# A change to a kernel

A Trainium2 kernel in Tile. Each change is traced through the code before it is run; then its result is given, and at the end why.

## The inputs

From the reference program:

~~~python
D_MODEL = 1024
BATCH = 1
SEQ = 512
DEPTH = 2
GRID_W = 64
CTX_LEN = 256
N_HEADS = 8
N_KV_HEADS = 2
HEAD_DIM = 64
Q_GROUP = N_HEADS // N_KV_HEADS
WINDOW = 128
ATTN_BLOCK = 128
ROPE_THETA = 10000.0
D_SSM = D_MODEL // 2
SSM_GROUP = 16
N_SSM_GROUPS = D_SSM // SSM_GROUP
SSM_STATE = 64
N_EXPERT_GROUPS = 4
EXPERTS_PER_GROUP = 8
N_EXPERTS = N_EXPERT_GROUPS * EXPERTS_PER_GROUP
TOP_K = 2
D_EXPERT = D_MODEL // 2
MOE_BLOCK = 128
Q_W = N_HEADS * HEAD_DIM
KV_W = N_KV_HEADS * HEAD_DIM
D_IN = Q_W + 2 * KV_W + D_SSM + 2 * D_MODEL
EPS = 1e-6
NEG_INF = -1e30
F32 = jnp.float32
kernel_name = 'hybrid_s5_swa_hmoe_prefix'
_drawn_inputs = setup_inputs
def setup_inputs(seed: int = 0) -> dict:
    key = jax.random.key(seed)
    ks = iter(jax.random.split(key, 40))
    nrm = lambda shape: jax.random.normal(next(ks), shape, F32)
    L2 = (DEPTH, 2, N_SSM_GROUPS)
    return {
        'x': nrm((BATCH, SEQ, D_MODEL)),
        'c': nrm((BATCH, D_MODEL)),
        'ctx': nrm((BATCH, CTX_LEN, D_MODEL)),
        'c_ctx': nrm((D_MODEL,)),
        'w_mod': nrm((DEPTH, D_MODEL, 6 * D_MODEL)) * (0.5 * D_MODEL ** -0.5),
        'b_mod': nrm((DEPTH, 6 * D_MODEL)) * 0.01,
        'g_norm1': 1.0 + 0.01 * nrm((DEPTH, D_MODEL)),
        'g_norm2': 1.0 + 0.01 * nrm((DEPTH, D_MODEL)),
        'w_in': nrm((DEPTH, D_MODEL, D_IN)) * D_MODEL ** -0.5,
        'attn_sink': 0.1 * nrm((DEPTH, N_HEADS)),
        'ssm_lam_re': -0.5 + 0.01 * nrm(L2 + (SSM_STATE,)),
        'ssm_lam_im': jnp.pi * jnp.arange(SSM_STATE, dtype=F32) + 0.01 * nrm(L2 + (SSM_STATE,)),
        'ssm_log_dt': jax.random.uniform(next(ks), L2, F32, minval=math.log(1e-3), maxval=math.log(1e-1)),
        'ssm_b_re': nrm(L2 + (SSM_STATE, SSM_GROUP)) * (2 * SSM_GROUP) ** -0.5,
        'ssm_b_im': nrm(L2 + (SSM_STATE, SSM_GROUP)) * (2 * SSM_GROUP) ** -0.5,
        'ssm_c_re': nrm(L2 + (SSM_GROUP, SSM_STATE)) * SSM_STATE ** -0.5,
        'ssm_c_im': nrm(L2 + (SSM_GROUP, SSM_STATE)) * SSM_STATE ** -0.5,
        'ssm_d': nrm((DEPTH, D_SSM)),
        'w_glu': nrm((DEPTH, D_SSM, D_SSM)) * D_SSM ** -0.5,
        'w_br_attn': nrm((DEPTH, Q_W, D_MODEL)) * Q_W ** -0.5,
        'w_br_ssm': nrm((DEPTH, D_SSM, D_MODEL)) * D_SSM ** -0.5,
        'w_out': nrm((DEPTH, D_MODEL, D_MODEL)) * D_MODEL ** -0.5,
        'w_router_group': nrm((DEPTH, D_MODEL, N_EXPERT_GROUPS)) * D_MODEL ** -0.5,
        'w_router_expert': nrm((DEPTH, D_MODEL, N_EXPERTS)) * D_MODEL ** -0.5,
        'w_exp_gate': nrm((DEPTH, N_EXPERTS, D_MODEL, D_EXPERT)) * D_MODEL ** -0.5,
        'w_exp_up': nrm((DEPTH, N_EXPERTS, D_MODEL, D_EXPERT)) * D_MODEL ** -0.5,
        'w_exp_down': nrm((DEPTH, N_EXPERTS, D_EXPERT, D_MODEL)) * D_EXPERT ** -0.5,
        'g_final': 1.0 + 0.01 * nrm((D_MODEL,)),
    }
def setup_inputs(seed=0):
    import zlib
    import numpy as np
    out = dict(_drawn_inputs(seed))
    spreads = {}
    factors = {'b_mod': 3.569,
     'g_norm1': 8.0,
     'g_norm2': 4.457,
     'attn_sink': 8.0,
     'ssm_lam_re': 8.0,
     'ssm_lam_im': 3.062,
     'ssm_log_dt': 3.433,
     'ssm_b_re': 3.676,
     'ssm_b_im': 3.594,
     'ssm_c_re': 3.769,
     'ssm_c_im': 4.125,
     'g_final': 6.238}
    for name, (base, spread) in spreads.items():
        noise = np.random.default_rng([zlib.crc32(name.encode()), seed]).standard_normal(out[name].shape)
        drawn = base * np.exp(spread * noise) if base else spread * noise
        out[name] = __import__('jax').numpy.asarray(drawn.astype(out[name].dtype))
    for name, factor in factors.items():
        out[name] = (out[name] * factor).astype(out[name].dtype)
    return out
~~~

## The kernel

This version passes the check below. Parts that the changes do not touch are left out, as marked.

~~~python
import math
from contextlib import ExitStack
import concourse.bass as bass
import concourse.tile as tile
from concourse import mybir
from concourse.bass import ds
F32 = mybir.dt.float32
F32R = mybir.dt.float32r
BF = mybir.dt.bfloat16
I32 = mybir.dt.int32
AF = mybir.ActivationFunctionType
OP = mybir.AluOpType
AX = mybir.AxisListType
ET = mybir.EngineType
D = 1024
S_LAT = 512
S_CTX = 256
NT = 6
DEPTH = 2
DIN = 3328
E_N = 32
DE = 512
CAP = 64
NB_MAX = 24
TWO_PI = 2.0 * math.pi
MAGIC = 12582912.0
EPS = 1e-6
C_ID = 0
C_J = 128
C_M01 = 256
C_EM = 384
C_EA = 401
C_R8 = 418
C_I64 = 426
C_EB = 490
C_TOK = 522
C_I24 = 538
C_ID16 = 562
C_K = 578
C_LT = 578
C_MP = 706
C_MN = 834
C_N = 962
O_U, O_K, O_V, O_Q, O_GS, O_GA = 0, 512, 640, 768, 1280, 2304
# ... lines 45 to 76 left out
def rope_table(np):
    f = 10000.0 ** (-np.arange(16, dtype=np.float64) / 16)
    t = np.arange(S_LAT)
    o = np.zeros((2, 2, 2, 2, 16, S_LAT), np.float32)
    for rc, pos in enumerate((t // 64, t % 64)):
        a = f[:, None] * pos[None, :]
        o[0, :, rc, :] = np.cos(a)
        o[1, :, rc, 0] = -np.sin(a)
        o[1, :, rc, 1] = np.sin(a)
    return o.reshape(2, 128, S_LAT).transpose(1, 0, 2)
def dap(ap, off, dims):
    return bass.AP(tensor=ap.tensor, offset=ap.offset + off, ap=[list(x) for x in dims])
N_MAIN, N_MT, N_MW, N_TEMP, N_LOW, N_FB = 24, 8, 6, 8, 7, 4
def weave(*lists):
    items = []
    for n, lst in enumerate(lists):
        for i, f in enumerate(lst):
            items.append(((i + 0.5) / len(lst), n, i, f))
    for _, _, _, f in sorted(items, key=lambda t: t[:3]):
        f()
class K:
    def __init__(self, es, tc, d, dbg=None):
# ... lines 99 to 104 left out
        self.const = ent(tc.tile_pool(name="const", bufs=1))
        self.main = ent(tc.tile_pool(name="main", bufs=1))
        self.temp = ent(tc.tile_pool(name="temp", bufs=N_TEMP))
        self.low = ent(tc.tile_pool(name="low", bufs=N_LOW))
        self.sm = ent(tc.tile_pool(name="sm", bufs=1))
        self.dram = ent(tc.tile_pool(name="scr", bufs=1, space=bass.MemoryType.DRAM))
        self.psum = ent(tc.tile_pool(name="ps", bufs=1, space=bass.MemoryType.PSUM))
    def m4(self, shape, name, dt=F32):
        return self.main.tile(shape, dt, tag="m4", name=name, bufs=N_MAIN)
    def mt(self, shape, name, dt=F32):
        return self.main.tile(shape, dt, tag="mt", name=name, bufs=N_MT)
    def mw(self, shape, name, dt=F32):
        return self.main.tile(shape, dt, tag="mw", name=name, bufs=N_MW)
    def t4(self, shape, name, dt=F32):
        return self.temp.tile(shape, dt, tag="t4", name=name)
    def s2k(self, shape, name, dt=F32):
        return self.low.tile(shape, dt, tag="s2k", name=name)
    def b1(self, name):
        return self.psum.tile([128, 512], F32, tag="b1", name=name, bufs=2)
    def a1(self, name):
        return self.psum.tile([128, 512], F32, tag="a1", name=name, bufs=2)
    def s2(self, name):
        return self.psum.tile([128, 1024], F32, tag="s2", name=name, bufs=2)
    def dma(self, out, in_):
        return self.nc.sync.dma_start(out, in_)
    def st(self, out, in_):
        return self.nc.scalar.dma_start(out, in_)
    def copy(self, out, in_):
        self.flip ^= 1
        if self.flip:
            return self.nc.vector.tensor_copy(out, in_)
        return self.nc.scalar.activation(out, in_, AF.Copy)
    def tap(self, name, ap):
        if name in self.dbg:
            self.nc.sync.dma_start(self.dbg[name], ap)
    def split(self, x, hi, lo, eng=None, scale=1.0):
        self.nc.scalar.activation(hi, x, AF.Copy, scale=scale)
        if scale != 1.0:
            self.nc.vector.scalar_tensor_tensor(lo, x, scale, hi.bitcast(F32), op0=OP.mult, op1=OP.subtract)
        else:
            (eng or self.nc.gpsimd).tensor_sub(lo, x, hi.bitcast(F32))
    def w3(self, src, shape, name, eng=None):
        raw = self.mw(shape, name)
        self.dma(raw, src)
        hi = self.mw(shape, name + "h", F32R)
        lo = self.mw(shape, name + "l", F32R)
        self.split(raw, hi, lo, eng)
        return hi, lo
    def w3h(self, src, name, eng=None):
        raw = self.s2k([128, 4, 128], name)
        self.dma(raw, src)
        w = self.mw([128, 2, 4, 128], name + "s", F32R)
        self.split(raw, w[:, 0], w[:, 1], eng)
        return w[:, 0], w[:, 1]
    def mm3(self, ps, w, x, start, stop):
        (wh, wl), (xh, xl) = w, x
        mm = self.nc.tensor.matmul
        mm(ps, wh, xh, start=start, stop=False)
        mm(ps, wh, xl, start=False, stop=False)
        mm(ps, wl, xh, start=False, stop=stop)
    def setup(self):
        nc, d = self.nc, self.d
        self.cT = self.const.tile([128, 8, 2], F32, name="cT")
        self.dma(self.cT, d["cc"])
        self.c = self.const.tile([128, C_K], F32, name="ctab")
# ... lines 170 to 173 left out
        self.bfc = self.const.tile([128, 4, 128], BF, name="bfc")
# ... lines 175 to 177 left out
        self.onesb = self.const.tile([128, 128], BF, name="onesb")
        nc.vector.memset(self.onesb, 1.0)
        self.cst = self.const.tile([128, 2], F32, name="cst")
        nc.vector.memset(self.cst[:, 0:1], EPS)
        nc.vector.memset(self.cst[:, 1:2], math.pi / 2)
        cs = self.const.tile([128, 8, 2], F32, name="cs")
        nc.scalar.activation(cs, self.cT, AF.Silu)
        self.ccT = self.const.tile([128, 8, 32], F32, name="ccT")
        nc.vector.tensor_copy(self.ccT.rearrange("p k (a r) -> p k a r", r=2),
                              cs[:, :, None, :].to_broadcast([128, 8, 16, 2]))
        self.zer = self.const.tile([128, 8], F32, name="zer")
        nc.vector.memset(self.zer, 0.0)
        self.xo = self.dram.tile([NT * 128, D], F32, name="xo")
    def mod(self, l):
        nc, d = self.nc, self.d
        w = d["w_mod"][l].rearrange("(p k) n -> p k n", k=8)
        md = self.dram.tile([2, 6144], F32, name=f"md{l}")
# ... lines 195 to 211 left out
            def begin(i=i, st=st, p0=p0):
                st["b"] = self.s2k([128, 512], "brow")
                for q in range(4):
                    self.dma(st["b"][32 * q:32 * q + 32],
                             dap(d["b_mod"], l * 6144 + (i * 4 + q) * 512, [[0, 32], [1, 512]]))
                if i != 1:
                    st["g"] = self.s2k([128, 512], "grow")
                    for q in range(2):
                        self.dma(st["g"][p0 + 32 * q:p0 + 32 * q + 32],
                                 dap(d["g_norm1" if i == 0 else "g_norm2"], l * D + q * 512, [[0, 32], [1, 512]]))
            def end(i=i, st=st, p0=p0):
                if "b" not in st:
                    begin(i, st, p0)
                brow, gr = st["b"], st.get("g")
                row = self.s2k([128, 512], "modrow")
                nc.vector.tensor_add(row, st["ps"][:, :512], brow)
                if i != 1:
                    nc.vector.scalar_tensor_tensor(row[p0:p0 + 64], row[p0:p0 + 64], 1.0, gr[p0:p0 + 64],
                                                   op0=OP.add, op1=OP.mult)
                for q in range(4):
                    (nc.gpsimd.dma_start if l == 0 and i == 0 else self.st)(dap(md, (i * 4 + q) * 512, [[6144, 2], [1, 512]]), row[32 * q:32 * q + 2])
            rounds.append(([begin] if l == 0 and i == 0 else []) + [lambda kk=kk, part=part: part(kk) for kk in range(4)] + [end])
        return rounds, md
    def vload(self, t, md, r, v, act=False):
        (self.nc.gpsimd.dma_start if act else self.dma)(t, dap(md, r * 6144 + v * D, [[0, 128], [1, D]]))
        return t
    def vrow(self, md, r, v, name, al=None, act=False):
        return self.vload((al or self.m4)([128, D], name), md, r, v, act)
    def rstd(self, xt, st=None):
        nc = self.nc
        st = st if st is not None else self.sm.tile([128, 2], F32, tag="rstd", name="rstd", bufs=4)
        junk = self.s2k([128, D], "junk", BF)
        nc.scalar.activation(junk, xt, AF.Square, accum_out=st[:, 0:1])
        nc.scalar.activation(st[:, 1:2], st[:, 0:1], AF.Sqrt, scale=1.0 / D, bias=self.cst[:, 0:1])
        nc.vector.reciprocal(st[:, 1:2], st[:, 1:2])
        return st[:, 1:2]
    def norm_mod(self, xt, out, G, SH, rs=None, eng=None):
        nc = self.nc
        nc.vector.scalar_tensor_tensor(out, xt, self.rstd(xt) if rs is None else rs, G, op0=OP.mult, op1=OP.mult)
        (eng or nc.vector).tensor_add(out, out, SH)
    def alloc_hT(self):
        self.hl = [[self.m4([128, 2, 512], "hTl" + "hl"[i], F32R) for _ in range(4)] for i in range(2)]
        self.hc = [[self.m4([128, 4, 256], "hTc" + "hl"[i], F32R) for _ in range(2)] for i in range(2)]
    def norm1_tile(self, T, xt, rows, rs=None, h=None, eng=None):
        nc = self.nc
        if h is None:
            h = self.t4([128, D], "h1")
        self.norm_mod(xt, h, *rows[T < 2], rs, eng)
        for hf in range(2):
            ps = self.a1("ph1")
# ... lines 262 to 274 left out
    def xl(self, k):
        return self.hl[0][k // 2][:, k % 2], self.hl[1][k // 2][:, k % 2]
    def xc(self, k):
        return self.hc[0][k // 4][:, k % 4], self.hc[1][k // 4][:, k % 4]
    def win(self, l, c0, name, eng=None):
        return self.w3(self.d["w_in"][l].rearrange("(k p) n -> p k n", p=128)[:, :, c0:c0 + 128], [128, 8, 128], name,
                       eng=eng)
    def gemm(self, w, lat=True, ctx=True, name="pg"):
        wh, wl = w
        pl = pc = None
        if lat:
            pl = self.b1(name + "l")
            for k in range(8):
                self.mm3(pl, (wh[:, k], wl[:, k]), self.xl(k), k == 0, k == 7)
        if ctx:
            pc = self.b1(name + "c")
            for k in range(8):
                self.mm3(pc[:, :256], (wh[:, k], wl[:, k]), self.xc(k), k == 0, k == 7)
        return pl, pc
    def u_tile(self, l, m):
        nc = self.nc
        pl, pc = self.gemm(self.win(l, O_U + m * 128, "wu"), name="pu")
        ut = self.t4([128, 8, 128], "ut")
        nc.vector.tensor_copy(ut[:, :, 32:96], pl.rearrange("p (c s) -> p s c", s=8))
        cv = pc[:, :256].rearrange("p (c s) -> p s c", s=8)
        nc.scalar.activation(ut[:, :, 0:32], cv, AF.Copy)
        nc.scalar.activation(ut[:, :, 96:128], cv, AF.Copy)
        for s in range(8):
            self.dma(dap(self.ud, s * 16 * 4096 + m * 8 * 128, [[128, 8], [4096, 16], [1, 128]]), ut[:, s])
    def rope(self, out, ps):
        nc = self.nc
        raw = self.s2k([128, 512], "rraw")
        nc.scalar.activation(raw, ps, AF.Copy)
        sw = self.s2k([128, 512], "rsw")
        nc.vector.stream_shuffle(sw, raw, [(i + 16) % 32 for i in range(32)])
        nc.gpsimd.tensor_mul(sw, sw, self.rt[:, 1])
        nc.vector.tensor_mul(out, ps, self.rt[:, 0])
        nc.vector.tensor_add(out, out, sw)
    def k_tile(self, l):
        pl, pc = self.gemm(self.win(l, O_K, "wk"), name="pk")
        self.kT = self.m4([128, 768], "kT")
        self.copy(self.kT[:, :256], pc[:, :256])
        self.rope(self.kT[:, 256:], pl)
    def v_tile(self, l):
        nc = self.nc
        pl, pc = self.gemm(self.win(l, O_V, "wv"), name="pv")
        vT = self.t4([128, 768], "vT")
        self.copy(vT[:, :256], pc[:, :256])
        self.copy(vT[:, 256:], pl)
        self.v = self.m4([128, NT, 128], "v")
        for t0, n in ((0, 2), (2, 4)):
            ps = self.a1("pvt")
            for t in range(n):
                nc.tensor.transpose(ps[:, t * 128:t * 128 + 128], vT[:, (t0 + t) * 128:(t0 + t + 1) * 128], self.ident)
            self.copy(self.v[:, t0:t0 + n], ps[:, :n * 128].rearrange("p (t e) -> p t e", t=n))
    def q_tile(self, l, g, ctx_out):
        if g % 2 == 0:
            self.ql.append(self.m4([128, 2, 512], "qTl"))
        pl, pc = self.gemm(self.win(l, O_Q + g * 128, "wq"), ctx=ctx_out, name="pq")
        if ctx_out:
            self.copy(self.qc[:, g], pc[:, :256])
        self.rope(self.ql[g // 2][:, g % 2], pl)
    def attn_prep(self, l, ctx_out):
        nc = self.nc
        sink = self.sm.tile([128, 8], F32, tag="sink", name="sink")
        self.dma(sink, dap(self.d["attn_sink"], l * 8, [[0, 128], [1, 8]]))
        self.nsink = self.sm.tile([128, 8], F32, tag="nsink", name="nsink")
        nc.vector.tensor_scalar(self.nsink, sink, -1.0, None, op0=OP.mult)
    def attn_alloc(self, ctx_out):
        self.al = [self.m4([128, 2, 512], "al") for _ in range(2)]
        self.ac = self.m4([128, 4, 256], "ac") if ctx_out else None
    def attn_part(self, T, gh):
        nc = self.nc
        n = T - 2
        keys = [0, 1]
        if n >= 0:
            keys += [2 + b for b in range(max(n - 1, 0), min(n + 1, 3) + 1)]
        ncol = len(keys) * 128
        runs = []
        i = 0
        while i < len(keys):
            j = i
            while j + 1 < len(keys) and keys[j + 1] == keys[j] + 1 and (j + 1) % 4 != 0:
                j += 1
            runs.append((i, j))
# ... lines 360 to 365 left out
        st = self.sm.tile([128, 5, 2, 2], F32, tag="ast", name="ast", bufs=2)
        P = {}
# ... lines 368 to 400 left out
        for i, kt in enumerate(keys):
# ... lines 402 to 406 left out
            PT = self.s2k([128, 512], "PT")
            self.copy(PT, pt)
            for kv in range(2):
                lo = kv * 64
                nc.tensor.matmul(po[lo:lo + 64, :256], self.v[:, kt, lo:lo + 64], PT[:, kv * 256:kv * 256 + 256],
                                 start=(i == 0), stop=(i == len(keys) - 1))
        pv = po[:, :256].rearrange("p (g q) -> p g q", g=2)
        if n >= 0:
            self.copy(self.al[gh][:, :, n * 128:n * 128 + 128], pv)
        else:
            self.copy(self.ac[:, gh * 2:gh * 2 + 2, T * 128:T * 128 + 128], pv)
    def ssm_prep(self, l, s, par=None):
        nc, d = self.nc, self.d
        V = nc.vector
        sm = self.sm
        tab = self.t4([128, 24, 32], "stab")
        used = []
        def t32(name):
            used.append(name)
            return tab[:, len(used) - 1]
        if par is None:
            par = sm.tile([128, 3, 32], F32, tag="spar", name="spar")
            self.dma(par, d["lam"][l])
        lr, li, ldt = par[:, 0], par[:, 1], par[:, 2]
        Cx = self.m4([128, 2, 32, 16], "sC")
        Bt = self.m4([128, 2, 32, 16], "sB")
        self.dma(Cx, d["bc"][l][:, 0:2])
        self.dma(Bt, d["bc"][l][:, 2:4])
# ... lines 435 to 448 left out
        V.tensor_scalar(r, r, math.pi, -math.pi, op0=OP.min, op1=OP.max)
        rt = t32("srt")
        V.tensor_scalar(rt, r, 1.0 / TWO_PI, None, op0=OP.mult)
        e1, ex, p, msk = t32("se1"), t32("sex"), t32("sp"), sm.tile([128, 32], mybir.dt.uint32, tag="smsk", name="smsk")
        xc = t32("sxc")
# ... lines 454 to 465 left out
        nc.scalar.activation(sh, r, AF.Sin, scale=0.5)
        nc.scalar.activation(s1, r, AF.Sin)
        mag = ex
        V.tensor_scalar(mag, e1, 1.0, None, op0=OP.add)
        V.tensor_mul(sh, sh, sh)
        V.tensor_mul(sh, sh, mag)
        V.scalar_tensor_tensor(nr, sh, -2.0, e1, op0=OP.mult, op1=OP.add)
        V.tensor_mul(ai, mag, s1)
        t1, t2 = t32("st1"), t32("st2")
        V.tensor_mul(t1, lr, lr)
        V.tensor_mul(t2, li, li)
        V.tensor_add(den, t1, t2)
        V.reciprocal(den, den)
        fr, fi = t32("sfr"), t32("sfi")
        V.tensor_mul(t1, nr, lr)
        V.tensor_mul(t2, ai, li)
        V.tensor_add(t1, t1, t2)
        V.tensor_mul(fr, t1, den)
        V.tensor_mul(t1, ai, lr)
        V.tensor_mul(t2, nr, li)
        V.tensor_sub(t1, t1, t2)
        V.tensor_mul(fi, t1, den)
        yield
        pw = self.m4([128, 2, 32, 16], "spw")
        a = self.t4([128, 32, 17], "spa")
        b = self.t4([128, 32, 17], "spb")
        V.tensor_mul(a, rt[:, :, None].to_broadcast([128, 32, 17]),
                     self.c[:, None, C_EA:C_EA + 17].to_broadcast([128, 32, 17]))
        V.tensor_scalar(b, a, MAGIC, MAGIC, op0=OP.add, op1=OP.subtract)
        V.tensor_sub(a, a, b)
        keep = sm.tile([128, 2, 32], F32, tag="skeep", name="skeep")
        tau = keep[:, 0]
        V.tensor_copy(tau, a[:, :, 16])
        sn = self.t4([128, 32, 16], "spsn")
        cn = self.t4([128, 32, 16], "spcn")
        nc.scalar.activation(sn, a[:, :, :16], AF.Sin, scale=TWO_PI)
        V.scalar_tensor_tensor(b[:, :, :16], a[:, :, :16], -1.0, a[:, :, :16], op0=OP.mult, op1=OP.max)
        nc.scalar.activation(cn, b[:, :, :16], AF.Sin, scale=-TWO_PI, bias=self.cst[:, 1:2])
        V.tensor_mul(a, lrd[:, :, None].to_broadcast([128, 32, 17]),
                     self.c[:, None, C_EM:C_EM + 17].to_broadcast([128, 32, 17]))
        nc.scalar.activation(b, a, AF.Exp)
        rho = keep[:, 1]
        V.tensor_copy(rho, b[:, :, 16])
        V.tensor_mul(pw[:, 0], b[:, :, :16], cn)
        V.tensor_mul(pw[:, 1], b[:, :, :16], sn)
        yield
        tm = self.t4([128, 2, 32, 16], "stm")
        frb = fr[:, :, None].to_broadcast([128, 32, 16])
        fib = fi[:, :, None].to_broadcast([128, 32, 16])
        V.tensor_mul(tm[:, 0], Bt[:, 0], fib)
        V.tensor_mul(tm[:, 1], Bt[:, 1], fib)
        V.tensor_mul(Bt[:, 0], Bt[:, 0], frb)
        V.tensor_sub(Bt[:, 0], Bt[:, 0], tm[:, 1])
        V.tensor_mul(Bt[:, 1], Bt[:, 1], frb)
        V.tensor_add(Bt[:, 1], Bt[:, 1], tm[:, 0])
        V.tensor_scalar(Cx[:, 1], Cx[:, 1], -1.0, None, op0=OP.mult)
        dd = sm.tile([128, 8], F32, tag="sdd", name="sdd")
        self.dma(dd, d["ssd"][l])
        kd = self.dram.tile([32, 16, 240], F32, name=f"kd{l}")
        yd = self.dram.tile([128, 32 * 96], F32, name=f"yd{l}")
        kf = self.dram.tile([128, 4096], F32, name=f"kf{l}")
        s.update(tau=tau, rho=rho, pw=pw, BC=(Cx, Bt), dd=dd, kd=kd, kf=kf, yd=yd, mats={}, W={})
    def outer(self, s, dst, g0, o, r, conj, E):
        pw, BC = s["pw"], s["BC"]
        sh = [128, 4, 8, 16]
        def P(ri):
            return pw[:, ri, g0:g0 + 4, o:o + 8, None].to_broadcast(sh)
        def M(ri):
            return BC[r][:, ri, g0:g0 + 4, None, :].to_broadcast(sh)
        fr, fi = (E.tensor_add, E.tensor_sub) if conj else (E.tensor_sub, E.tensor_add)
        t = self.s2k(sh, "cm")
        E.tensor_mul(dst[:, 0], P(0), M(0))
        E.tensor_mul(t, P(1), M(1))
        fr(dst[:, 0], dst[:, 0], t)
        t = self.s2k(sh, "cm")
        E.tensor_mul(dst[:, 1], P(0), M(1))
        E.tensor_mul(t, P(1), M(0))
        fi(dst[:, 1], dst[:, 1], t)
    def ssm_W(self, s, b, E, t4=False):
        W = (self.t4 if t4 else self.mt)([128, 2, 4, 8, 16], "sW")
        self.outer(s, W, b * 4, 0, 1, False, E)
        s["W"][b] = W
    def ssm_mats(self, l, s, b):
        nc = self.nc
        V, G = nc.vector, nc.gpsimd
        g0 = b * 4
        UD = self.m4([128, 2, 4, 128], "UD")
        self.dma(UD[:, 0], dap(self.ud, b * 512, [[4096, 128], [1, 512]]))
        Kf = self.s2k([128, 4, 128], "Kf")
        self.dma(Kf, dap(s["kf"], b * 512, [[4096, 128], [1, 512]]))
        self.ssm_W(s, b, G)
        rot = self.mt([128, 2, 4, 128], "srot")
        a = self.s2k([128, 4, 128], "ra")
        G.tensor_mul(a, s["tau"][:, g0:g0 + 4, None].to_broadcast([128, 4, 128]),
                     self.c[:, None, C_J:C_J + 128].to_broadcast([128, 4, 128]))
# ... lines 561 to 567 left out
        CA = self.mt([128, 2, 4, 8, 16], "sCA")
        self.outer(s, CA, g0, 8, 0, True, V)
        s["mats"][b] = dict(CA=CA, rot=rot, U=UD[:, 0], D0=UD[:, 1], Kf=Kf)
    def ssm_win(self, s, b):
        nc = self.nc
        W = s["W"].pop(b)
        Win = self.mt([128, 2, 4, 128], "sWin")
        for ri in range(2):
            pt = self.a1("pWt")
            for g in range(4):
                nc.tensor.transpose(pt[:, g * 128:g * 128 + 128], W[:, ri, g].rearrange("p s m -> p (s m)"), self.ident)
            self.copy(Win[:, ri], pt.rearrange("p (g c) -> p g c", g=4))
        s["mats"][b]["Win"] = Win
    def ssm_kern(self, l, s, c):
        nc = self.nc
        V = nc.vector
# ... lines 584 to 586 left out
        for dr in range(2):
            r0 = dr * 64
            for gq in range(2):
                W = s["W"][2 * c + gq]
# ... lines 591 to 598 left out
        del s["W"][2 * c], s["W"][2 * c + 1]
        Kt = self.s2k([128, 2, 15, 16], "Kt")
        kf = pk[0][:, :256].rearrange("p (a s m) -> p a s m", a=2, s=8)
        kr = pk[1][:, :256].rearrange("p (a s m) -> p a s m", a=2, s=8)
        V.tensor_copy(Kt[:, :, 0:7], kf[:, :, 0:7])
        nc.scalar.activation(Kt[:, :, 8:15], kr[:, :, 1:8], AF.Copy)
        tk = self.sm.tile([128, 2, 16], F32, tag="tk", name="tk")
# ... lines 606 to 613 left out
    def ssm_kern1(self, l, s, c):
        g0 = c * 8
        kd = s["kd"]
        KT = self.t4([128, 8, 128], "KT")
        for t in range(8):
            self.dma(KT[t * 16:t * 16 + 16], dap(kd, g0 * 3840 + (7 - t) * 16, [[240, 16], [3840, 8], [1, 128]]))
        s["KT"] = KT
    def ssm_kern2(self, l, s, c):
        nc = self.nc
        g0 = c * 8
        KT = s["KT"]
        Kf = self.t4([128, 8, 128], "Kfs")
        for hf in range(2):
            pt = self.a1("pKt")
            for g in range(4):
                nc.tensor.transpose(pt[:, g * 128:g * 128 + 128], KT[:, hf * 4 + g], self.ident)
            self.copy(Kf[:, hf * 4:hf * 4 + 4], pt.rearrange("p (g c) -> p g c", g=4))
        self.st(dap(s["kf"], g0 * 128, [[4096, 128], [1, 1024]]), Kf.rearrange("p g c -> p (g c)"))
    def ssm_pre(self, l, par=None):
        s = {}
        prep = self.ssm_prep(l, s, par)
        out = [[lambda: next(prep, None)] for _ in range(5)]
        for c in range(4):
            out.append([lambda c=c: self.ssm_W(s, 2 * c, self.nc.vector, l),
                        lambda c=c: self.ssm_W(s, 2 * c + 1, self.nc.gpsimd, l),
                        lambda c=c: self.ssm_kern(l, s, c)])
            out.append([lambda c=c: self.ssm_kern1(l, s, c)])
            out.append([lambda c=c: self.ssm_kern2(l, s, c)])
        return s, out
    def ssm_in(self, l, s, b, ctx_out):
        nc = self.nc
        V, G = nc.vector, nc.gpsimd
        ncol = 96 if ctx_out else 64
        m = s["mats"][b]
        U = m["U"]
# ... lines 649 to 653 left out
        pvv = pv.rearrange("p (r c) -> p r c", r=2)
        def rt(ri):
            return m["rot"][:, ri].rearrange("p g c -> p (g c)")
        T1 = self.t4([128, 2, 512], "T1")
        T2 = self.t4([128, 2, 512], "T2")
        V.tensor_mul(T1, pvv, rt(0)[:, None, :].to_broadcast([128, 2, 512]))
        V.tensor_mul(T2, pvv, rt(1)[:, None, :].to_broadcast([128, 2, 512]))
        V.tensor_add(T1[:, 0], T1[:, 0], T2[:, 1])
        V.tensor_sub(T1[:, 1], T1[:, 1], T2[:, 0])
        Z = T1
        ZS = self.t4([128, 2, 512], "ZS")
# ... lines 665 to 674 left out
        def rx(ri):
            return m["rot"][:, None, ri, :, 32:32 + ncol].to_broadcast([128, 2, 4, ncol])
# ... lines 677 to 683 left out
    def ssm_out(self, l, s, b, ctx_out):
# ... lines 685 to 688 left out
        X, U, CA = m["X"], m["U"], m["CA"]
        py = self.a1("py")
# ... lines 691 to 695 left out
        Y = self.s2k([128, 4, ncol], "sY")
# ... lines 697 to 716 left out
    def glu_tile(self, l, s, m, ctx_out):
        nc = self.nc
        if m == 0:
            self.sr = [self.m4([128, 2, 512], "sr") for _ in range(2)]
            if ctx_out:
                self.src = self.m4([128, 4, 256], "src")
        wh, wl = self.w3h(self.d["w_glu"][l].rearrange("(k p) n -> p k n", p=128)[:, :, m * 128:m * 128 + 128], "wglu")
        todo = [(512, lambda k: (s["zl"][0][k // 2][:, k % 2], s["zl"][1][k // 2][:, k % 2]),
                 self.sr[m // 2][:, m % 2])]
        if ctx_out:
            todo.append((256, lambda k: (s["zc"][0][:, k], s["zc"][1][:, k]), self.src[:, m]))
        for n, x, dst in todo:
            ps = self.b1("pglu")
            for k in range(4):
                self.mm3(ps[:, :n], (wh[:, k], wl[:, k]), x(k), k == 0, k == 3)
            sg = self.s2k([128, 512], "sg")
            nc.scalar.activation(sg[:, :n], ps[:, :n], AF.Tanh, scale=0.5)
            zh, zl = x(m)
            nc.gpsimd.tensor_add(dst, zh.bitcast(F32), zl.bitcast(F32))
            nc.vector.scalar_tensor_tensor(dst, sg[:, :n], 1.0, dst, op0=OP.add, op1=OP.mult)
    def halves(self, xl, xc, name, scale):
        out = []
        for x in list(xl) + ([xc] if xc is not None else []):
            hi, lo = self.mt(list(x.shape), name + "h", F32R), self.mt(list(x.shape), name + "l", F32R)
            self.split(x, hi, lo, self.nc.vector, scale)
            out.append((hi, lo))
        return out
    def gate_tile(self, l, m, which, ctx_out, eng=None):
        nc = self.nc
        pl, pc = self.gemm(self.win(l, (O_GS, O_GA)[which] + m * 128, "wg", eng), True, ctx_out, name="pg")
        for ps, n, o in ((pl, 512, 0), (pc, 256, 512)):
            if ps is not None:
                g = self.s2k([128, 512], "gs")
                nc.scalar.activation(g[:, :n], ps[:, :n], AF.Tanh, scale=0.5)
                self.st(self.gd[which][m, :, o:o + n], g[:, :n])
    def br_tile(self, l, m, which, x, ctx_out, eng=None):
        nc, d = self.nc, self.d
        if which == 0 and m == 0:
            self.ml = [self.m4([128, 2, 512], "mgl") for _ in range(4)]
            self.mc = [self.mt([128, 4, 256], "mgc") for _ in range(2)] if ctx_out else None
        bh, bl = self.w3h(d[("w_br_ssm", "w_br_attn")[which]][l].rearrange("(k p) n -> p k n", p=128)
                          [:, :, m * 128:m * 128 + 128], "wbr", eng)
        todo = [(512, 0, lambda k: (x[k // 2][0][:, k % 2], x[k // 2][1][:, k % 2]), self.ml[m // 2][:, m % 2])]
        if ctx_out:
# ... lines 761 to 770 left out
    def merged_split(self, T):
        hi, lo = self.mw([128, 8, 128], "mlh", F32R), self.mw([128, 8, 128], "mll", F32R)
        if T < 2:
            src = [(self.mc[i][:, :, T * 128:T * 128 + 128], 4) for i in range(2)]
        else:
            src = [(self.ml[i][:, :, (T - 2) * 128:(T - 1) * 128], 2) for i in range(4)]
        k = 0
        for x, n in src:
            self.split(x, hi[:, k:k + n], lo[:, k:k + n], self.nc.vector, 0.5)
            k += n
        return hi, lo
    def load_wo(self, l, k):
        src = self.d["w_out"][l].rearrange("(k p) n -> p k n", p=128)
        hi, lo = self.m4([128, D], "woh", F32R), self.m4([128, D], "wol", F32R)
        for n in range(2):
            cs = slice(n * 512, n * 512 + 512)
            raw = self.s2k([128, 512], "wor")
            self.dma(raw, src[:, k, cs])
            self.split(raw, hi[:, cs], lo[:, cs], self.nc.vector if k % 2 else None)
        return hi, lo
    def out_tile(self, l, i, T, rows, lg, h2d, xt):
# ... lines 792 to 805 left out
        self.norm_mod(xt, h2, G2, sh2)
        nc.gpsimd.dma_start(h2d[i * 128 + 1:i * 128 + 129], h2)
        hT = self.t4([128, 8, 128], "h2T")
        for hf in range(2):
            pt = self.a1("ph2")
            for k in range(4):
                kk = hf * 4 + k
                nc.tensor.transpose(pt[:, k * 128:k * 128 + 128], h2[:, kk * 128:kk * 128 + 128], self.ident)
            self.copy(hT[:, hf * 4:hf * 4 + 4], pt.rearrange("p (k c) -> p k c", k=4))
        pl = self.a1("plg")
        for k in range(8):
            nc.tensor.matmul(pl[:, :36], hT[:, k], self.wr[:, k], start=(k == 0), stop=(k == 7))
        nc.vector.tensor_copy(lg[:, i], pl[:, :36])
    def route(self, l, lg, nt):
        nc = self.nc
        V = nc.vector
        sm = self.sm
        work = []
        def carve(n):
            if not work or work[-1][1] + n > 1024:
                work.append([self.t4([128, 1024], "rwork"), 0])
            t, o = work[-1]
            work[-1][1] = o + n
            return t[:, o:o + n]
        def tl(name, w):
            n = nt
            for x in w:
                n *= x
            a = carve(n)
            if len(w) == 1:
                return a.rearrange("p (t a) -> p t a", t=nt)
            return a.rearrange("p (t a b) -> p t a b", t=nt, a=w[0])
        L = lg[:, :nt]
        gl, le = L[:, :, 0:4], L[:, :, 4:36]
        r8 = self.c[:, C_R8:C_R8 + 8]
        def first_max(vals, n, name):
            mx = tl(name + "m", [1])
            V.tensor_reduce(mx, vals, axis=AX.X, op=OP.max)
            eq = tl(name + "e", [n])
            V.tensor_tensor(eq, vals, mx.to_broadcast([128, nt, n]), op=OP.is_equal)
            V.tensor_mul(eq, eq, r8[:, None, :n].to_broadcast([128, nt, n]))
            mk = tl(name + "k", [1])
            V.tensor_reduce(mk, eq, axis=AX.X, op=OP.max)
            oh = tl(name + "o", [n])
            V.tensor_tensor(oh, eq, mk.to_broadcast([128, nt, n]), op=OP.is_equal)
            return mx, oh
# ... lines 852 to 858 left out
        V.reciprocal(gp, sg)
        pr = tl("rpr", [4, 8])
        V.tensor_mul(pr.rearrange("p t g e -> p (t g) e"), le.rearrange("p t (g e) -> p t g e", g=4),
                     ohg[:, :, :, None].to_broadcast([128, nt, 4, 8]))
        sel = tl("rsel", [8])
        V.tensor_reduce(sel, pr.rearrange("p t g e -> p t e g"), axis=AX.X, op=OP.add)
        m1, oh1 = first_max(sel, 8, "r1")
        sel2 = tl("rsel2", [8])
# ... lines 867 to 871 left out
        w = sm.tile([128, nt, 2], F32, tag="rw", name="rw")
# ... lines 873 to 877 left out
        OH = carve(2 * nt * 32).rearrange("p (k t e) -> p k t e", k=2, t=nt)
# ... lines 879 to 882 left out
        A = sm.tile([128, nt, 32], BF, tag="rA", name="rA")
# ... lines 884 to 898 left out
        nb = carve(32)
        V.tensor_scalar(nb, cnt, 1.0 / CAP, 1.0 / (2 * CAP) - 0.5 - 1.0 / CAP, op0=OP.mult, op1=OP.add)
        V.tensor_scalar(nb, nb, MAGIC, MAGIC, op0=OP.add, op1=OP.subtract)
        V.tensor_scalar(nb, nb, 0.0, None, op0=OP.max)
# ... lines 903 to 907 left out
        V.tensor_sub(db, inc, nb)
        V.tensor_scalar(db, db, float(CAP), float(E_N * CAP - CAP), op0=OP.mult, op1=OP.add)
        eb = self.c[:, C_EB:C_EB + 32]
        V.tensor_sub(db, db, eb)
        q = sm.tile([128, 3, 2, nt], F32, tag="rq", name="rq")
# ... lines 913 to 918 left out
        ov = sm.tile([128, 2, nt], F32, tag="rov", name="rov")
        V.tensor_scalar(ov, q[:, 0], float(CAP), None, op0=OP.is_ge)
        V.tensor_mul(ov, ov, q[:, 2])
        V.tensor_add(ov, ov, q[:, 1])
        slot = sm.tile([128, 2, nt], F32, tag="rslot", name="rslot")
        V.tensor_add(slot, ov, q[:, 0])
        pi = self.b1("pidx")
        R = self.t4([128, 2, nt, 64], "rR")
        for k in range(2):
            for t in range(nt):
                V.tensor_scalar(R[:, k, t], self.c[:, C_I64:C_I64 + 64], q[:, 0, k, t:t + 1], None, op0=OP.is_equal)
                TK = sm.tile([128, 32], F32, tag="rTK", name="rTK", bufs=2)
                V.tensor_scalar(TK, OH[:, k, t], self.c[:, C_TOK + t:C_TOK + t + 1], None, op0=OP.mult)
                tv = TK.rearrange("p (a h) -> p h a", h=2)
                for hf in range(2):
                    nc.tensor.matmul(pi[hf * 64:hf * 64 + 64, 0:16], R[:, k, t], tv[:, hf],
                                     start=(k == 0 and t == 0), stop=(k == 1 and t == nt - 1))
        idx = sm.tile([128, 16], I32, tag="ridx", name="ridx")
        V.tensor_copy(idx, pi[:, 0:16])
        pw = self.b1("pwsl")
        for k in range(2):
            for t in range(nt):
                TK = sm.tile([128, 32], F32, tag="rTK", name="rWK", bufs=2)
# ... lines 942 to 946 left out
        wsl = sm.tile([128, 16], F32, tag="rwsl", name="rwsl")
        V.tensor_copy(wsl, pw[:, 0:16])
        srow = []
        for k in range(2):
# ... lines 951 to 962 left out
        bef = sm.tile([1, NB_MAX + 1], F32, tag="rbef", name="rbef")
# ... lines 964 to 966 left out
        befi = sm.tile([1, NB_MAX + 1], I32, tag="rbefi", name="rbefi")
        V.tensor_copy(befi, bef)
        return dict(w=w, slot=slot, wsl=wsl, srow=srow, idx=idx, befi=befi)
    def pair_w(self, l, es):
        d = self.d
        W = [[[], [], []] for _ in es]
        out = []
        def load(lst, nm, e, per, q):
            w = d[nm][l][ds(e, 1)].rearrange("a (k p) f -> p (a k) f", p=128)
            self.xw = (self.xw + 1) % (5 if l else 4)
            t = (self.mw if self.xw == 0 else self.m4)([128, per, 1024 // per], "xw")
            self.dma(t, w[:, q * per:(q + 1) * per])
            lst.append(t)
# ... lines 980 to 985 left out
    def start_w(self, l):
        self.W, self.loads = [], []
        for pr in range(16):
            W, ld = self.pair_w(l, (pr * 2, pr * 2 + 1))
            self.W.append(W)
            self.loads += ld
        self.loaded = 0
    def load_to(self, n):
        while self.loaded < min(n, len(self.loads)):
            self.loads[self.loaded]()
            self.loaded += 1
    def expert_h(self, W, xT, col):
        nc = self.nc
        wg, wu, _ = W
        pg = self.b1("pgu")
        for k in range(8):
            for i, ws in enumerate((wg, wu)):
                for hf in range(2):
                    nc.tensor.matmul(pg[hf * 64:hf * 64 + 64, i * 256:i * 256 + 256], xT[:, k, col:col + 64],
                                     ws[k // 2][:, k % 2, hf * 256:hf * 256 + 256],
                                     start=(k == 0 and i == 0), stop=(k == 7), skip_group_check=True)
        sg = self.s2k([128, 256], "esg")
        nc.scalar.activation(sg, pg[:, :256], AF.Silu)
        hm = self.s2k([128, 256], "ehm")
        nc.vector.tensor_mul(hm, pg[:, 256:512], sg)
        pt = self.a1("pht")
        for j in range(2):
            nc.tensor.transpose(pt[:, j * 128:j * 128 + 128], hm[:, j * 128:j * 128 + 128], self.ident)
        hT = self.s2k([128, 2, 2, 64], "ehT")
        nc.vector.tensor_copy(hT, pt[:, :256].rearrange("p (j h s) -> p j h s", j=2, h=2))
        return hT
    def pair_y(self, W, hT, wsl, al=None):
        nc = self.nc
        n = len(W) * 64
        py = self.s2("pye")
        for f in range(4):
            for hf in range(2):
                for e in range(len(W)):
                    nc.tensor.matmul(py[e * 64:e * 64 + 64, hf * 512:hf * 512 + 512], hT[e][:, f % 2, f // 2],
                                     W[e][2][f][:, 0, hf * 512:hf * 512 + 512], start=(f == 0), stop=(f == 3))
        al = al or self.t4
        yh, yl = al([n, D], "yh", F32R), al([n, D], "yl", F32R)
        nc.scalar.activation(yh, py[:n], AF.Copy, scale=wsl)
        nc.vector.scalar_tensor_tensor(yl, py[:n], wsl, yh.bitcast(F32), op0=OP.mult, op1=OP.subtract)
        return yh, yl
    def scatter(self, y, rt, val, eng):
        nc = self.nc
        n = y[0].shape[0]
        nt = len(self.x)
        RT = self.t4([n, nt * 128], "RT", F32R)
        nc.vector.tensor_scalar(RT, rt["srow"][0][:n], val, None, op0=OP.is_equal)
        nc.vector.scalar_tensor_tensor(RT, rt["srow"][1][:n], val, RT.bitcast(F32), op0=OP.is_equal, op1=OP.add)
        for i in range(nt):
            ps = self.s2("pacc")
            for hf in range(2):
                for j in range(2):
                    nc.tensor.matmul(ps[:, hf * 512:hf * 512 + 512], RT[:, i * 128:i * 128 + 128],
                                     y[j][:, hf * 512:hf * 512 + 512], start=(j == 0), stop=(j == 1))
            t = self.t4([128, D], "gy")
            nc.vector.tensor_mul(t, ps, self.gt2[i > 3])
            eng.tensor_add(self.x[i], self.x[i], t)
    def moe(self, l, h2d, rt, nt, look, between, late):
        nc = self.nc
        W = self.W
        todo = None
        def gather(pr):
            xg = self.t4([128, D], "xg")
            nc.gpsimd.indirect_dma_start(out=xg, out_offset=None, in_=h2d,
                                         in_offset=bass.IndirectOffsetOnAxis(ap=rt["idx"][:, pr:pr + 1], axis=0))
            return xg
        for pr in range(16):
            self.load_to(pr * 24 + look)
            if pr == 0:
                xg = gather(0)
            xT = self.t4([128, 8, 128], "xT")
            for hf in range(2):
                pt = self.a1("pxT")
                for k in range(4):
                    kk = hf * 4 + k
                    nc.tensor.transpose(pt[:, k * 128:k * 128 + 128], xg[:, kk * 128:kk * 128 + 128], self.ident)
                self.copy(xT[:, hf * 4:hf * 4 + 4], pt.rearrange("p (k c) -> p k c", k=4))
            if pr < 15:
                xg = gather(pr + 1)
            hT = [self.expert_h(W[pr][0], xT, 0)]
            self.load_to(pr * 24 + 8 + look)
            if todo:
                self.scatter(*todo)
            hT.append(self.expert_h(W[pr][1], xT, 64))
            self.load_to(pr * 24 + 16 + look)
            y = self.pair_y(W[pr], hT, rt["wsl"][:, pr:pr + 1], self.m4 if pr == 15 else None)
            todo = (y, rt, self.c[:, C_TOK + pr:C_TOK + pr + 1], nc.vector if pr == 15 else nc.gpsimd)
            for f in between.get(pr, []):
                f()
        late()
        self.overflow(l, h2d, rt, nt)
        self.scatter(*todo)
    def overflow(self, l, h2d, rt, nt):
        nc, tc = self.nc, self.tc
        ctr = self.sm.tile([128, 1], F32, tag="octr", name="octr")
        nc.vector.memset(ctr, float(E_N * CAP))
        nblk = nc.values_load(rt["befi"][0:1, NB_MAX:NB_MAX + 1], min_val=0, max_val=NB_MAX)
        with tc.For_i(0, nblk, 1) as ib:
            ev = nc.values_load(rt["befi"][0:1, ds(ib, 1)], engines=(ET.SP,), min_val=0, max_val=E_N - 1)
            W, ld = self.pair_w(l, (ev,))
            for f in ld:
                f()
            rel = self.sm.tile([128, 2, nt], F32, tag="orel", name="orel")
            nc.vector.tensor_scalar(rel, rt["slot"], ctr[:, 0:1], None, op0=OP.subtract)
            val = self.sm.tile([64, 1], F32, tag="oval", name="oval")
            nc.vector.tensor_add(val, ctr[0:64], self.c[0:64, C_TOK:C_TOK + 1])
            nc.vector.tensor_scalar(ctr, ctr, float(CAP), None, op0=OP.add)
            pi = self.b1("poi")
            for k in range(2):
                for t in range(nt):
                    R = self.sm.tile([128, 64], F32, tag="rR", name="oR", bufs=1)
                    nc.vector.tensor_scalar(R, self.c[:, C_I64:C_I64 + 64], rel[:, k, t:t + 1], None, op0=OP.is_equal)
                    tw = self.sm.tile([128, 2], F32, tag="rtw", name="otw", bufs=2)
                    nc.vector.tensor_copy(tw[:, 0:1], self.c[:, C_TOK + t:C_TOK + t + 1])
                    nc.vector.tensor_copy(tw[:, 1:2], rt["w"][:, t, k:k + 1])
                    nc.tensor.matmul(pi[0:64, 0:2], R, tw, start=(k == 0 and t == 0), stop=(k == 1 and t == nt - 1))
            oi = self.sm.tile([64, 1], I32, tag="oidx", name="oidx")
            nc.vector.tensor_copy(oi, pi[0:64, 0:1])
            ow = self.sm.tile([64, 1], F32, tag="ow", name="ow")
            nc.vector.tensor_copy(ow, pi[0:64, 1:2])
            xg = self.t4([64, D], "oxg")
            nc.gpsimd.indirect_dma_start(out=xg, out_offset=None, in_=h2d,
                                         in_offset=bass.IndirectOffsetOnAxis(ap=oi[:, 0:1], axis=0))
            xT = self.t4([128, 8, 64], "oxT")
            pt = self.b1("poxT")
            for k in range(8):
                nc.tensor.transpose(pt[:, k * 64:k * 64 + 64], xg[:, k * 128:k * 128 + 128], self.ident[0:64, 0:64])
            nc.vector.tensor_copy(xT, pt.rearrange("p (k c) -> p k c", k=8))
            y = self.pair_y(W, [self.expert_h(W[0], xT, 0)], ow[:, 0:1])
            self.scatter(y, rt, val[:, 0:1], nc.vector)
    def xin(self, l, T):
        if l:
            return self.xo[T * 128:T * 128 + 128]
        if T < 2:
            return self.d["ctx"][T * 128:T * 128 + 128]
        return self.d["x"][(T - 2) * 128:(T - 1) * 128]
    def mixer(self, l, s, fill3, kern):
        ctx_out = l < DEPTH - 1
        self.gd = [self.dram.tile([8, 128, 768], F32, name=f"gd{l}_{i}") for i in range(2)]
        self.rt = self.m4([128, 2, 512], "rtab")
        self.dma(self.rt, self.d["rope"])
        self.attn_prep(l, ctx_out)
        self.ql = []
        if ctx_out:
            self.qc = self.m4([128, 4, 256], "qTc")
        dense = [lambda: self.k_tile(l), lambda: self.v_tile(l)]
        dense += [lambda g=g: self.q_tile(l, g, ctx_out) for g in range(4)]
        dense += [lambda m=m: self.gate_tile(l, m, 0, ctx_out) for m in range(8)]
        nf = len(fill3) * N_FB // 5
        ssm = []
        for b in range(8):
            ssm.append(lambda b=b: self.ssm_in(l, s, b, ctx_out))
            if b % 2 == 0:
                ssm += kern[b // 2 * 5:b // 2 * 5 + 5]
            if b < 7:
                ssm.append(lambda b=b: self.ssm_mats(l, s, b + 1))
                ssm.append(lambda b=b: self.ssm_win(s, b + 1))
            ssm.append(lambda b=b: self.ssm_out(l, s, b, ctx_out))
        self.ssm_mats(l, s, 0)
        self.ssm_win(s, 0)
        weave(ssm, dense, fill3[:nf])
        att = [lambda: self.attn_alloc(ctx_out)]
        att += [lambda T=T, gh=gh: self.attn_part(T, gh)
                for T in ([0, 1] if ctx_out else []) + [2, 3, 4, 5] for gh in range(2)]
        h = {}
        def half(w):
            h[w] = self.halves(*((self.sr, self.src if ctx_out else None) if w == 0 else (self.al, self.ac)), "sa"[w], (0.5, 1.0)[w])
        dense = [lambda: self.z_split(s, ctx_out)] + [lambda m=m: self.glu_tile(l, s, m, ctx_out) for m in range(4)]
        dense += [lambda: half(0)] + [lambda m=m: self.br_tile(l, m, 0, h[0], ctx_out) for m in range(8)]
# ... lines 1159 to 1164 left out
    def run(self):
        nc, d = self.nc, self.d
        self.setup()
        par = self.sm.tile([128, 3, 32], F32, tag="spar", name="spar")
# ... lines 1169 to 1177 left out
        gate = self.last_wm[5][0:1, 0, 0:1]
        xs = {T: self.m4([128, D], "x0") for T in order}
        for T in order:
            nc.vector.tensor_copy(xs[T][0:1, 0:1], gate)
# ... lines 1182 to 1185 left out
        rs = self.sm.tile([128, NT, 36], F32, tag="lg", name="rs6")
        rs = {T: self.rstd(xs[T], rs[:, T, 0:2]) for T in order}
        self.alloc_hT()
        for T in order:
            self.norm1_tile(T, xs[T], rows, rs[T], eng=nc.gpsimd if T % 2 else None)
        for l in range(DEPTH):
            last = l == DEPTH - 1
            tiles = [2, 3, 4, 5] if last else [2, 3, 4, 5, 0, 1]
            nt = len(tiles)
            fill = []
            if not last:
# ... lines 1197 to 1200 left out
            self.ud = self.dram.tile([128, 4096], F32, name=f"ud{l}")
# ... lines 1202 to 1209 left out
            self.wr = self.sm.tile([128, 8, 36], F32, tag="wr", name="wr")
            self.dma(self.wr, d["w_rt"][l].rearrange("(k p) n -> p k n", p=128))
            h2d = self.dram.tile([nt * 128 + 1, D], F32, name=f"h2d{l}")
            self.st(h2d[0:1].rearrange("a (p c) -> p (a c)", p=128), self.zer)
            lg = self.sm.tile([128, NT, 36], F32, tag="lg", name="lg")
# ... lines 1215 to 1224 left out
            self.load_to(27)
            rt = self.route(l, lg, nt)
            self.tap(f"idx{l}", rt["idx"])
            between = {}
            if not last:
# ... lines 1230 to 1235 left out
            def late(last=last, md1=None if last else md1, wh=wh):
                if last:
                    wh["gf"] = self.m4([128, D], "gf")
                    self.dma(wh["gf"], dap(d["g_final"], 0, [[0, 128], [1, D]]))
                else:
                    wh["rows"] = {c: (self.vrow(md1, int(c), 1, "G1"), self.vrow(md1, int(c), 0, "SH1"))
                                  for c in (False, True)}
            self.moe(l, h2d, rt, nt, 28 if last else 24, between, late)
            if not last:
                md = md1
                s = s1
                self.alloc_hT()
            for i, T in enumerate(tiles):
# ... lines 1249 to 1253 left out
                else:
                    self.dma(self.xo[T * 128:T * 128 + 128], xt)
                    self.norm1_tile(T, xt, wh["rows"], eng=nc.gpsimd)
def kernel_body(tc, d, dbg=None, layers=DEPTH):
    with ExitStack() as es:
        K(es, tc, d, dbg).run()
# ... lines 1260 to 1276 left out
    def gp(t):
        return t.transpose(0, 1, 3, 2).reshape(DEPTH, 128, 32)
# ... lines 1279 to 1286 left out
def kernel(**inputs):
# ... lines 1288 to 1293 left out
    for name, a in prepare(inputs).items():
        arrays[f"in_{name}_dram"] = a
        d[name] = nc.dram_tensor(f"in_{name}_dram", a.shape, _mybir.dt.from_np(a.dtype), kind="ExternalInput").ap()
    d["out"] = nc.dram_tensor("out_0_dram", (S_LAT, D), F32, kind="ExternalOutput").ap()
# ... lines 1298 to 1302 left out
~~~

## The check

Each version is built for the chip and then run in the instruction-level simulator with its race detector on. The run must end, and the outputs must be finite and agree with the reference within bounds. A version can fail by a data race, a semaphore race, a deadlock, NaN or inf, wrong values, a read of memory that it has not written, or a refusal by the build. The simulator fills memory that was never written with NaN and refuses most reads of bytes that still belong to an earlier tile. Tile gives a tile its slot at its first write; tiles of one tag take their slots in the order in which the code first writes them, while other ready work may be reordered; a deadlock over slots is found when the kernel is built.

## Change 1, to the kernel above

~~~diff
--- before.py
+++ after.py
@@ -496,8 +496,8 @@
         keep = sm.tile([128, 2, 32], F32, tag="skeep", name="skeep")
         tau = keep[:, 0]
         V.tensor_copy(tau, a[:, :, 16])
-        sn = self.t4([128, 32, 16], "spsn")
-        cn = self.t4([128, 32, 16], "spcn")
+        sn = self.s2k([128, 32, 16], "spsn")
+        cn = self.s2k([128, 32, 16], "spcn")
         nc.scalar.activation(sn, a[:, :, :16], AF.Sin, scale=TWO_PI)
         V.scalar_tensor_tensor(b[:, :, :16], a[:, :, :16], -1.0, a[:, :, :16], op0=OP.mult, op1=OP.max)
         nc.scalar.activation(cn, b[:, :, :16], AF.Sin, scale=-TWO_PI, bias=self.cst[:, 1:2])
@@ -1028,13 +1028,15 @@
         nc.scalar.activation(yh, py[:n], AF.Copy, scale=wsl)
         nc.vector.scalar_tensor_tensor(yl, py[:n], wsl, yh.bitcast(F32), op0=OP.mult, op1=OP.subtract)
         return yh, yl
-    def scatter(self, y, rt, val, eng):
-        nc = self.nc
-        n = y[0].shape[0]
-        nt = len(self.x)
-        RT = self.t4([n, nt * 128], "RT", F32R)
+    def slot_map(self, rt, n, val):
+        nc = self.nc
+        RT = self.t4([n, len(self.x) * 128], "RT", F32R)
         nc.vector.tensor_scalar(RT, rt["srow"][0][:n], val, None, op0=OP.is_equal)
         nc.vector.scalar_tensor_tensor(RT, rt["srow"][1][:n], val, RT.bitcast(F32), op0=OP.is_equal, op1=OP.add)
+        return RT
+    def scatter(self, y, RT, engs):
+        nc = self.nc
+        nt = len(self.x)
         for i in range(nt):
             ps = self.s2("pacc")
             for hf in range(2):
@@ -1043,7 +1045,7 @@
                                      y[j][:, hf * 512:hf * 512 + 512], start=(j == 0), stop=(j == 1))
             t = self.t4([128, D], "gy")
             nc.vector.tensor_mul(t, ps, self.gt2[i > 3])
-            eng.tensor_add(self.x[i], self.x[i], t)
+            engs[i % len(engs)].tensor_add(self.x[i], self.x[i], t)
     def moe(self, l, h2d, rt, nt, look, between, late):
         nc = self.nc
         W = self.W
@@ -1066,6 +1068,7 @@
                 self.copy(xT[:, hf * 4:hf * 4 + 4], pt.rearrange("p (k c) -> p k c", k=4))
             if pr < 15:
                 xg = gather(pr + 1)
+            RT = self.slot_map(rt, 128, self.c[:, C_TOK + pr:C_TOK + pr + 1])
             hT = [self.expert_h(W[pr][0], xT, 0)]
             self.load_to(pr * 24 + 8 + look)
             if todo:
@@ -1073,7 +1076,7 @@
             hT.append(self.expert_h(W[pr][1], xT, 64))
             self.load_to(pr * 24 + 16 + look)
             y = self.pair_y(W[pr], hT, rt["wsl"][:, pr:pr + 1], self.m4 if pr == 15 else None)
-            todo = (y, rt, self.c[:, C_TOK + pr:C_TOK + pr + 1], nc.vector if pr == 15 else nc.gpsimd)
+            todo = (y, RT, (nc.vector, nc.vector, nc.vector, nc.gpsimd) if pr == 15 else (nc.gpsimd,))
             for f in between.get(pr, []):
                 f()
         late()
@@ -1116,7 +1119,7 @@
                 nc.tensor.transpose(pt[:, k * 64:k * 64 + 64], xg[:, k * 128:k * 128 + 128], self.ident[0:64, 0:64])
             nc.vector.tensor_copy(xT, pt.rearrange("p (k c) -> p k c", k=8))
             y = self.pair_y(W, [self.expert_h(W[0], xT, 0)], ow[:, 0:1])
-            self.scatter(y, rt, val[:, 0:1], nc.vector)
+            self.scatter(y, self.slot_map(rt, CAP, val[:, 0:1]), (nc.vector,))
     def xin(self, l, T):
         if l:
             return self.xo[T * 128:T * 128 + 128]
~~~

### Trace

1. Hunks in order.
 - `ssm_prep`: `sn` and `cn`, both `[128, 32, 16]` F32, move from tag "t4" (8 slots) to "s2k" (7 slots).
 - `scatter` splits. `slot_map(rt, n, val)` builds `RT` (t4, F32R, `[n, nt*128]`). `scatter(y, RT, engs)` keeps the matmuls on "s2", the "gy" tile and the add.
 - The add picks `engs[i % len(engs)]`.
 - `moe`: `RT` is built after `gather(pr + 1)` and before the first `expert_h`.
 - `todo` carries `RT` and an engine tuple, which for pr 15 is V, V, V, G.
 - `overflow`: calls `slot_map(rt, CAP, val[:, 0:1])`, then scatters with `(nc.vector,)`.

2. `sn` and `cn` in s2k. Each takes 32*16*4 = 2048 bytes per partition. The tag already holds `[128, 512]` F32, also 2048 bytes, so the slot does not grow. The writers are the two Sin activations, and the readers are `V.tensor_mul(pw[:, 0], b[:, :, :16], cn)` and its partner with `sn`. All of them come before the next `yield`, so neither tile outlives its section. The views `a[:, :, :16]` and `b[:, :, :16]` have the same 32 by 16 shape as before.

3. Could s2k run out of its 7 slots? In `moe` the between functions run after `pair_y`, whose matmuls are the last readers of both "ehT" tiles. "esg" and "ehm" died inside `expert_h`. So `sn` and `cn` are 2 of 7. At the start of the run a mod round can hold "brow" and "grow", and its `end` adds "modrow", giving 3 + 2 = 5 even if these all overlapped. The lines of `part` and of `run` that pair these are left out. Beside these five there are two spare slots.

4. t4 in `moe`, first trip, pr = 0. First writes in code order: xg(0), xT(0), xg(1), RT(0), yh(0), yl(0). `todo` is None, so there is no gy. After xT(0) is copied, xg(0) is dead. At the end xg(1), RT(0), yh(0) and yl(0) live on: 4 slots, where the old code had 3. `slot_map` reads `len(self.x)` already at pr 0, while the old first read was in pr 1. The line that sets `self.x` is left out (`run` or `out_tile`). The residual tiles come from the output stage before `route`, and nothing printed after it creates them.

5. Middle trip, pr = 7. On entry: xg(7), RT(6), yh(6), yl(6). xT(7) makes 5. xg(7) then dies, leaving 4, and xg(8) makes 5. RT(7) makes 6. `expert_h` takes no t4. In `scatter(*todo)` each gy makes 7, and one gy's death allows the next. After the sixth, RT(6), yh(6), yl(6) die along with gy, leaving xT(7), xg(8), RT(7). `hT` of the second expert still reads xT(7), which dies after it. yh(7) and yl(7) come on top of two or three. So the peak without fill is 7 of 8.

6. Does a fill tile that outlives a between call exceed 8? `tab` lives over the five prep entries because `fr` and `fi` are slices of it read in the last section. It then makes 7 + 1 = 8. `KT`, made in `ssm_kern1` and read in `ssm_kern2`, which are separate entries of `out`, likewise makes 8. `tab` and `KT` never coexist, since the kern entries follow the prep entries in the list. The W tiles (`self.t4` when `l` is 1) are made and consumed within one entry: `del s["W"][2 * c], s["W"][2 * c + 1]` follows in the same list. Eight is exactly the pool, so a slot always frees from accessors earlier in code order.

7. Peak inside a between call. Base: xg(pr+1), RT(pr), yh, yl = 4. The prep section holds `tab`, `a`, `b`: total 7. With `sn` and `cn` still in t4 this count in code order would be 9. The next section holds `tab` and `tm`: 6. A W pair: 4 + 2 = 6. `ssm_kern2` holds `KT` and `Kfs`: 4 + 2 = 6. The hidden parts of `ssm_prep` and `ssm_kern` may hold more; beside the tiles just counted, the visible temporaries there use `t32`, `sm` or `s2k`. The between assignment itself is left out.

8. Could "srow" occupy t4 slots for the whole loop? Its allocation lies in left-out lines of `route`. In the old code the between peak with prep was 3 + 5 = 8, and the scatter peak with `KT` or `tab` was 7. Two resident t4 tiles would have given 10 and 9, so if these fills run in `moe`, the passing version rules that out. Where the fills are placed is not printed, so this inference is conditional.

9. Last trip, pr = 15. No xg(16). RT(15) is in t4, and yh and yl are in m4 as before. `late()` takes only m4. `overflow` then runs with RT(15) resident across `For_i`. Its body holds oxg, then oxT, then yh, yl, RT, gy: at most 4 at once, plus RT(15) = 5. The final `scatter(*todo)` reads RT(15), which no loop tile can overwrite because its last reader is still ahead.

10. Values of RT. `val` is `self.c[:, C_TOK + pr:...]` with the same pr as its y. The old tuple carried the same column. `rt["srow"]` is fixed after `route`, so building it earlier yields the same matrix. `todo` binds the RT of the current pr, and the call for the previous pair sits after the new `RT = ...` but uses the tuple's object, not the name. So pair 6's y meets pair 6's RT.

11. Overflow shapes. `n = len(W) * 64 = 64 = CAP`. RT is `[64, nt*128]`, `val` is `[64, 1]`, and y is `[64, D]`, so the contraction is 64 on both operands. This equals the old `y[0].shape[0]`.

12. Engine tuple. For nt = 6 at pr 15, i = 0, 1, 2, 4, 5 go to Vector and i = 3 goes to GpSimd. For nt = 4, i = 3 goes to GpSimd. Operands `self.x[i]` and gy are SBUF; the PSUM tile `ps` is read only by `nc.vector.tensor_mul`. This respects the Trainium skill's PSUM page, which bars GpSimd from PSUM. Is x[3] raced by the overflow's Vector add? Both instructions name the same tile, so the dependency tracking puts a wait between them. gy is likewise released only after the GpSimd read.

13. Weighing. No printed line gives a wrong value, a dropped wait or an illegal operand. The riskiest new access is RT(pr), held across the previous scatter together with `KT` or `tab`. It reaches exactly 8 of 8 t4 slots, and the `N_TEMP` of 8 closes it. The other tight place, the prep section, is eased by `sn = self.s2k(...)`. A slot deadlock would need an extra resident tile from unseen lines. The forecast is a pass.

Verdict before the run: it passes the check (chance of passing: 79 in 100).

### Result

The version deadlocked.

~~~text
DeadlockException: Deadlock detected!
Tile octr_17480 (needed by I-17481, InstMemset from kernel.py::1088) is waiting for a slot of tag 'octr' (without tag= or offset=, a tile's tag is its name) of pool 'sm' (bufs=1); all of that tag's slots are held by octr_10107.
Tile sW_10871 (needed by I-10873, InstTensorTensor from kernel.py::537) is waiting for a slot of tag 'mt' of pool 'main' (bufs=8); all of that tag's slots are held by srow_6202, srow_6213, xt_5380, xt_5381, xt_5382, xt_5383, xt_5384, xt_5385.
Tile oxg_10251 (needed by I-10123, BassTileLoopBlock from kernel.py::1090) is waiting for a slot of tag 't4' of pool 'temp' (bufs=8); only 1 of that tag's slots is held (by RT_9943), but this control-flow block can't start until as many are free as its body uses.
If the tiles on a line above must be live at the same time, raise bufs= for their tag or give some of them another tag.
  line 1301, in kernel: with _tile.TileContext(nc, schedule_with_timeline_sim=True) as tc:
~~~

## Trying a fix

The third line is the root: the loop block of `overflow`, asking through oxg_10251, finds one t4 slot held, by RT_9943, and cannot start. With seven of eight free, its body must use all eight. The count agrees: oxg, oxT, yh, yl, RT and up to six gy make eleven tiles over eight slots. Step 9's count of tiles live at once was the wrong measure. The change sets it off by building pair 15's `RT` before `overflow`, while its only reader, the last `scatter`, comes after. The sW_10871 and octr_17480 lines follow: srow and xt serve that last scatter, octr_10107 the stuck loop. No t4 tile may live across the block. Building this one map after `overflow` supplies that; m4 would add a tenant there.

~~~diff
--- before.py
+++ after.py
@@ -1069,5 +1069,5 @@
             if pr < 15:
                 xg = gather(pr + 1)
-            RT = self.slot_map(rt, 128, self.c[:, C_TOK + pr:C_TOK + pr + 1])
+            RT = None if pr == 15 else self.slot_map(rt, 128, self.c[:, C_TOK + pr:C_TOK + pr + 1])
             hT = [self.expert_h(W[pr][0], xT, 0)]
             self.load_to(pr * 24 + 8 + look)
@@ -1082,5 +1082,6 @@
         late()
         self.overflow(l, h2d, rt, nt)
-        self.scatter(*todo)
+        y, _, engs = todo
+        self.scatter(y, self.slot_map(rt, 128, self.c[:, C_TOK + 15:C_TOK + 16]), engs)
     def overflow(self, l, h2d, rt, nt):
         nc, tc = self.nc, self.tc
~~~

With no t4 tile held across the loop, the block can claim all eight slots. The final map uses column 15 and the unchanged `srow`, so its values stand. Pairs 0 to 14 keep the early map. Only RT_9943 remained in t4 at the block, so the fills before it got through; the second layer's loop receives the same cure. Its trips hold fewer gy tiles. The residual risk is a fault hidden behind the first loop. Chance of passing: 92 in 100.

The patched version passed the check.

The pass confirms that pair 15's map in t4 stood in the loop block's way, and that nothing behind it failed; the patched version was not run on a chip. The patch is a cure. It gives up only the early map of pair 15, now built after `overflow`. "srow and xt serve that last scatter" is wrong for srow: in the failing version that scatter reads the `RT` already made, and the last printed reader of `rt["srow"]` is the `slot_map` call in the stuck loop. For xt it rests on left-out lines. The `sn` and `cn` move was never run alone.

## Why change 1 failed

The deciding rule is the message's "can't start until as many are free as its body uses": a loop block that itself makes all the t4 tiles it uses needs its whole t4 demand, at most all eight slots, free at entry. The last map waited for a scatter placed behind the block. Before the change, `scatter` made its own `RT` after `overflow`, and pair 15's `y` was in m4, so none of these tiles crossed the loop in t4.

On a chip. The build stops while the instructions are being ordered, so no program exists and nothing reaches a chip.

The trace in hindsight. Step 9 went wrong. It found the right tile, "RT(15) resident across `For_i`", but then counted "at most 4 at once, plus RT(15) = 5". That is a running peak, with slots taken and freed one tile at a time.

The printed hint was `self.m4 if pr == 15 else None` in the call of `pair_y`: the passing code kept out of t4 the two tiles of pair 15 that outlive `overflow`, and `RT` had just joined them.

Step 13 ranked RT held beside `KT` or `tab` as the riskiest access, which the message does not name. Its claim that a slot deadlock "would need an extra resident tile from unseen lines" was false: the resident tile was made on a printed line. The counts of steps 5 to 7 bear on the trips before the block, where no fault was reported. Step 8's inference about "srow" points the right way: the message shows srow in tag mt.

To carry over. When a change makes a tile live across a `For_i` whose body uses only tiles of its own in that tag, check the tag against the whole slot demand of the loop body (at most all the tag's slots), which must be free at entry, and not against a running peak. A neighbouring tile moved to another tag only for that trip, as `yh` and `yl` were, marks the constraint.
